# A change to a kernel

A Trainium2 kernel in raw Bass. Each change is traced through the code before it is run; then its result is given, and at the end why.

## The inputs

From the reference program:

~~~python
D_MODEL = 1024
BATCH = 1
SEQ = 512
DEPTH = 2
CHUNK = 64
Q_BLOCK = 128
A_WIDTH = D_MODEL // 2
A_HEADS = 4
A_DK = A_WIDTH // A_HEADS
A_DV = A_WIDTH // A_HEADS
B_WIDTH = D_MODEL - A_WIDTH
B_HEADS = 4
B_HEAD_DIM = B_WIDTH // (2 * B_HEADS)
EVEN_IN = 4 * A_WIDTH + 3 * B_WIDTH
C_HEADS = 16
C_HEAD_DIM = D_MODEL // C_HEADS
ODD_IN = 4 * D_MODEL + C_HEADS
D_FF = -(-8 * D_MODEL // (3 * 256)) * 256
N_EVEN = (DEPTH + 1) // 2
N_ODD = DEPTH // 2
ALPHA = (2 * DEPTH) ** 0.25
BETA = (8 * DEPTH) ** -0.25
MASK_VALUE = -1e30
kernel_name = "hybrid_hgrn2_diffattn_fox_deepnorm"
F32 = jnp.float32
_drawn_inputs = setup_inputs
def setup_inputs(seed: int = 0) -> dict:
    key = jax.random.key(seed)
    ks = jax.random.split(key, 21)
    nrm = lambda k, shape, s: jax.random.normal(k, shape, F32) * s
    d_in = D_MODEL ** -0.5
    return {
        "x": nrm(ks[0], (BATCH, SEQ, D_MODEL), 1.0),
        "even_w_in": nrm(ks[1], (N_EVEN, D_MODEL, EVEN_IN), d_in),
        "even_w_out": nrm(ks[2], (N_EVEN, D_MODEL, D_MODEL), d_in * BETA),
        "hgrn_lb_logits": nrm(ks[3], (N_EVEN, A_WIDTH), 0.1),
        "diff_lq1": nrm(ks[4], (N_EVEN, B_HEAD_DIM), 0.1),
        "diff_lk1": nrm(ks[5], (N_EVEN, B_HEAD_DIM), 0.1),
        "diff_lq2": nrm(ks[6], (N_EVEN, B_HEAD_DIM), 0.1),
        "diff_lk2": nrm(ks[7], (N_EVEN, B_HEAD_DIM), 0.1),
        "hgrn_norm_g": 1.0 + nrm(ks[8], (N_EVEN, A_DV), 0.02),
        "diff_norm_g": 1.0 + nrm(ks[9], (N_EVEN, 2 * B_HEAD_DIM), 0.02),
        "fox_w_in": nrm(ks[10], (N_ODD, D_MODEL, ODD_IN), d_in),
        "fox_w_out": nrm(ks[11], (N_ODD, D_MODEL, D_MODEL), d_in * BETA),
        "fox_b_f": 2.0 + nrm(ks[12], (N_ODD, C_HEADS), 0.1),
        "fox_qnorm_g": 1.0 + nrm(ks[13], (N_ODD, C_HEAD_DIM), 0.02),
        "fox_knorm_g": 1.0 + nrm(ks[14], (N_ODD, C_HEAD_DIM), 0.02),
        "ffn_w1": nrm(ks[15], (DEPTH, D_MODEL, 2 * D_FF), d_in),
        "ffn_w2": nrm(ks[16], (DEPTH, D_FF, D_MODEL), D_FF ** -0.5 * BETA),
        "ln1_g": 1.0 + nrm(ks[17], (DEPTH, D_MODEL), 0.02),
        "ln1_b": nrm(ks[18], (DEPTH, D_MODEL), 0.02),
        "ln2_g": 1.0 + nrm(ks[19], (DEPTH, D_MODEL), 0.02),
        "ln2_b": nrm(ks[20], (DEPTH, D_MODEL), 0.02),
    }
def setup_inputs(seed=0):
    import zlib
    import numpy as np
    out = dict(_drawn_inputs(seed))
    spreads = {}
    factors = {'diff_lq1': 3.054,
     'diff_lk1': 8.0,
     'diff_lq2': 8.0,
     'diff_lk2': 3.491,
     'hgrn_norm_g': 8.0,
     'diff_norm_g': 8.0,
     'fox_b_f': 64.0,
     'fox_qnorm_g': 8.0,
     'fox_knorm_g': 8.0}
    for name, (base, spread) in spreads.items():
        noise = np.random.default_rng([zlib.crc32(name.encode()), seed]).standard_normal(out[name].shape)
        drawn = base * np.exp(spread * noise) if base else spread * noise
        out[name] = __import__('jax').numpy.asarray(drawn.astype(out[name].dtype))
    for name, factor in factors.items():
        out[name] = (out[name] * factor).astype(out[name].dtype)
    return out
~~~

## The kernel

This version passes the check below. Parts that the changes do not touch are left out, as marked.

~~~python
import math
from contextlib import ExitStack
import concourse.bass as bass
from concourse import mybir
F32 = mybir.dt.float32
F32R = mybir.dt.float32r
BF16 = mybir.dt.bfloat16
U16 = mybir.dt.uint16
ALU = mybir.AluOpType
ACT = mybir.ActivationFunctionType
AX_X = mybir.AxisListType.X
P = 128
D = 1024
TS = 512
NT = TS // P
KD = D // P
DEPTH = 2
AH = 4
FH = 16
# ... lines 20 to 23 left out
ALPHA = (2 * DEPTH) ** 0.25
# ... lines 25 to 38 left out
def weight_chunks(w):
# ... lines 40 to 42 left out
    def token_major(stage, m, n0, k0, nk, width=512):
# ... lines 44 to 48 left out
    def tail(l, mixer_out):
# ... lines 50 to 55 left out
        for half in range(2):
            k0 = 0
# ... lines 58 to 88 left out
def build(nc, w, out):
# ... lines 90 to 93 left out
    with ExitStack() as ctx:
# ... lines 95 to 107 left out
        x_res = place("x_res", [NT, D], F32, 4)
        xT_hi = place("xT_hi", [KD, TS], F32R, 4)
        xT_lo = place("xT_lo", [KD, TS], F32R, 4)
# ... lines 111 to 118 left out
        small = place("small", [48], F32, 4)
# ... lines 120 to 145 left out
        junk, e = take("junk", [P], F32, e)
# ... lines 147 to 152 left out
        rows_even, e2 = take("rows_even", [2, D], F32, 3 * AH * TS)
        rows_fox, _ = take("rows_fox", [2, D], F32, 4 * TS)
        assert 2 * D <= 4 * TS and e2 <= 3 * AH * TS + 2 * TS + 3 * P + 20 * P
        rows_ffn, _ = take("rows_ffn", [2, D], F32, 0)
        norm_rows = [rows_even, rows_ffn, rows_fox, rows_ffn]
        qk, e = take("qk", [2, 2, 2, TS], F32, 0)
        v_all, e = take("v_all", [NT, D], F32, e)
# ... lines 160 to 176 left out
        assert top[0] <= nc.sbuf_top, (top[0], nc.sbuf_top)
        banks = ctx.enter_context(nc.psum_tensor("banks", [P, 8, 512], F32))
        psum = [banks[:, b, :] for b in range(8)]
        def sem(name):
            return ctx.enter_context(nc.semaphore(name))
        w_loaded = [sem(f"w_loaded{i}") for i in range(RAW)]
        hi_ready, lo_ready, w_used = sem("hi_ready"), sem("lo_ready"), sem("w_used")
        consts_in, out_done = sem("consts_in"), sem("out_done")
        rows_in = [sem(f"norm{l}_rows_in") for l in range(DEPTH)]
        x_in = [sem(f"x{t}_in") for t in range(NT)]
        lam_in, ident_in = sem("lam_in"), sem("ident_in")
        bank_full = [sem(f"bank{b}_full") for b in range(8)]
        freed = {"act": [sem(f"bank{b}_read_act") for b in range(8)],
                 "dve": [sem(f"bank{b}_read_dve") for b in range(8)]}
        act_step, dve_step = sem("act_step"), sem("dve_step")
        T_hi, T_lo = sem("T_hi"), sem("T_lo")
        S = {}
# ... lines 194 to 200 stand in the diff
              "sq_done", "qsum", "qroot", "qn_done", "qk_done", "v_done", "g_done", "act_free",
              "fmax", "fexp", "fnorm", "fpT_a", "fpT_b", "c_split", "c_in", "o_gated", "o_hi", "o_lo")
        chunk_used = {}
        PAIR = {(t, t): t for t in range(NT)} | {(0, 1): 4, (2, 3): 5, (0, 2): 6, (0, 3): 7, (1, 2): 8, (1, 3): 9}
        uses, bank_count, last = {}, [0] * 8, [None] * 8
        read_count = {"act": [0] * 8, "dve": [0] * 8}
        n_masks = 2 + len(LEVELS)
# ... lines 208 to 220 left out
        lam_loads = [(lam_rows[:, i * HD:(i + 1) * HD], w[n][0:1, :].to_broadcast([P, HD]))
                     for i, n in enumerate(("diff_lq1", "diff_lk1", "diff_lq2", "diff_lk2"))]
# ... lines 223 to 226 left out
        def hi(c, a, n):
            return w_hi[c % RING][:, a:a + n]
        def lo(c, a, n):
            return w_lo[c % RING][:, a:a + n]
# ... lines 231 to 274 left out
        for j, part in enumerate(FOX_PARTS):
# ... lines 276 to 283 left out
        def heads_at(i):
# ... lines 285 to 290 left out
            part, j = "qk".index(stage[3]), int(stage[4])
# ... lines 292 to 331 left out
        def groups_of(c):
            stage = chunks[c][0]
            i = stage_chunks[stage].index(c)
            if stage.startswith("foxg"):
                return [(stage, 0), (stage, 1)]
            if stage in ("a_f", "a_q", "a_g", "b_q", "b_k"):
                return [(stage, 2 * i), (stage, 2 * i + 1)]
            if i % 2 == 1:
                return [(stage, t) for t in range(NT)]
            return []
# ... lines 342 to 358 left out
        def _(pe):
            mm = nc.tensor.matmul
            def open_bank(key, bank, reader):
                if last[bank]:
                    who, count = last[bank]
                    pe.wait_ge(freed[who][bank], count)
                read_count[reader][bank] += 1
                bank_count[bank] += 1
                last[bank] = (reader, read_count[reader][bank])
                uses[key] = (bank, bank_count[bank], reader)
                return psum[bank]
            def close_bank(key, ins):
                ins.then_inc(bank_full[uses[key][0]], 1)
            def used_with_bank(c, key):
                chunk_used[c] = (bank_full[uses[key][0]], uses[key][1])
# ... lines 374 to 380 left out
            def next_gemm_bank():
                gid[0] += 1
                return (gid[0] - 1) % gemm_banks[0]
            def products(acc, l_hi, l_lo, r_hi, r_lo, first, final):
                mm(acc, l_hi, r_lo, start=first, stop=False)
                mm(acc, l_lo, r_hi, start=False, stop=False)
                return mm(acc, l_hi, r_hi, start=False, stop=final)
            def weights_in(c):
                pe.wait_ge(hi_ready, c + 1)
                pe.wait_ge(lo_ready, c + 1)
# ... lines 391 to 405 left out
            def token_chunk(c, reader, src_hi, src_lo, k_base, first, final, width=512, places=None):
                stage, _, size = chunks[c]
                nk = size // width
                weights_in(c)
                for t in range(NT):
                    key = (stage, t) if not isinstance(final, tuple) else (*final, t)
                    if first:
                        open_bank((stage, "acc", t, c), places[t] if places else next_gemm_bank(), reader)
                        acc_bank[t] = uses[(stage, "acc", t, c)]
                    acc = psum[acc_bank[t][0]][:, 0:width]
                    for k in range(nk):
                        tok = slice(t * P, (t + 1) * P)
                        ins = products(acc, src_hi[:, k_base + k, tok], src_lo[:, k_base + k, tok],
                                       hi(c, k * width, width), lo(c, k * width, width),
                                       first and k == 0, bool(final) and k == nk - 1)
                    if final:
                        uses[key] = acc_bank[t]
                        close_bank(key, ins)
                    if t == NT - 1:
                        if final:
                            used_with_bank(c, key)
# ... lines 427 to 429 left out
            acc_bank = [None] * NT
            def columns(stage, reader, src_hi=xT_hi, src_lo=xT_lo, places=None):
                a, b = stage_chunks[stage]
                yield from token_chunk(a, reader, src_hi, src_lo, 0, True, False, places=places)
                yield from token_chunk(b, reader, src_hi, src_lo, 4, False, True)
# ... lines 435 to 437 left out
            def turn_tile(tag, t, src, ready, first_bank, rounds=(0, 1)):
                for r in rounds:
                    if r == rounds[0]:
                        ready()
                    key = (tag, t, r)
                    at_bank = first_bank[r] if isinstance(first_bank, tuple) else first_bank + r - rounds[0]
                    acc = open_bank(key, at_bank, "dve")
                    for j in range(4):
                        f = (4 * r + j) * P
                        ins = nc.tensor.transpose(acc[:, j * P:(j + 1) * P], src[:, t, f:f + P], ident[:, :])
                    close_bank(key, ins)
            def wait_tiles(n):
# ... lines 450 to 457 stand in the diff
            def even_out():
                a, b, c2, d2 = stage_chunks["out0"]
                rest = token_chunk(b, "dve", xT_hi, xT_lo, 4, False, ("out0", 0))
                begun = {}
                accs = (6, 7, 3, 0)
                def turn(t):
                    turn_tile("o0", t, o_even, lambda: pe.wait_ge(S["o_ready"], t + 1), 2, (1,))
                def begin(t):
                    open_bank(("out0", 1, "acc", t), accs[t], "dve")
                    begun[t] = uses[("out0", 1, "acc", t)]
                    weights_in(c2)
                    tok = slice(t * P, (t + 1) * P)
                    for k in range(4):
                        ins = products(psum[accs[t]][:, :], o_hi_e[:, k, tok], o_lo_e[:, k, tok],
                                       hi(c2, k * 512, 512), lo(c2, k * 512, 512), k == 0, False)
                    if t == NT - 1:
                        used_alone(c2, ins)
                def first(t):
                    pe.wait_ge(S["od_hi"], t + 1)
                    pe.wait_ge(S["od_lo"], t + 1)
                    next(rest)
                src = [(c2, o_hi_e, o_lo_e, 0), (d2, xT_hi, xT_lo, 4)]
                def second(t):
                    acc_bank[t] = begun[t]
# ... lines 482 to 509 left out
            def out_tiles(l, first, src, turn_banks):
                parts = range(len(src))
                def second(t):
                    open_bank((f"out{l}", 1, "acc", t), (2, 3, 0, 1)[t], "dve")
                    acc_bank[t] = uses[(f"out{l}", 1, "acc", t)]
                    tail_tile((f"out{l}", 1), t, src, parts, True)
# ... lines 516 to 533 left out
            def fox_out():
                a, b, c2, d2 = stage_chunks["out1"]
                drain(first_out[1])
                rest = token_chunk(b, "dve", xT_hi, xT_lo, 4, False, ("out1", 0))
                def first(t):
                    pe.wait_ge(S["o_hi"], PAIRS - 1 + t + 1)
                    pe.wait_ge(S["o_lo"], PAIRS - 1 + t + 1)
                    next(rest)
                out_tiles(1, first, [(c2, o_hi4, o_lo4, 0), (d2, xT_hi, xT_lo, 4)], ((4, 5), (2, 3), (6, 7), (4, 5)))
            def tail_tile(name, t, parts, which, start=False):
                key = (*name, t)
                acc = psum[acc_bank[t][0]][:, :]
                tok = slice(t * P, (t + 1) * P)
                for n in which:
                    c, src_hi, src_lo, k0 = parts[n]
# ... lines 549 to 554 stand in the diff
                                       start and n == 0 and k == 0, n == len(parts) - 1 and k == nk - 1)
                    if n == len(parts) - 1:
                        uses[key] = acc_bank[t]
                        close_bank(key, ins)
                        if t == NT - 1:
                            used_with_bank(c, key)
                    elif t == NT - 1:
                        used_alone(c, ins)
            def down_tiles(l, parts):
                tile = lambda t, which: tail_tile((f"down{l}", 1), t, parts, which)
                if l == 1:
                    for t in range(NT):
                        tile(t, range(3))
# ... lines 568 to 583 left out
            def up_product(l, j, half):
                c = chunk_at(f"up{l}", j)
                weights_in(c)
                if half == 0:
                    wait_tiles(turned_tiles[0] + NT // 2)
                tok = slice(half * (TS // 2), (half + 1) * (TS // 2))
                for part in range(2):
                    key = (f"up{l}", j, part)
                    if half == 0:
                        open_bank(key, next_gemm_bank(), "act" if part == 0 else "dve")
                    acc = psum[uses[key][0]][:, tok]
                    for k in range(KD):
                        a = part * KD * P + k * P
                        ins = products(acc, hi(c, a, P), lo(c, a, P), xT_hi[:, k, tok], xT_lo[:, k, tok],
# ... lines 598 to 602 left out
            def swiglu(l):
# ... lines 604 to 606 left out
                for j, c in enumerate(stage_chunks[f"up{l}"]):
# ... lines 608 to 610 left out
                    for part in range(2):
                        key = (f"up{l}", j, part)
                        acc = open_bank(key, next_gemm_bank(), "act" if part == 0 else "dve")
                        for k in range(KD):
                            a = part * KD * P + k * P
                            ins = products(acc[:, :], hi(c, a, P), lo(c, a, P), xT_hi[:, k, :],
                                           xT_lo[:, k, :], k == 0, k == KD - 1)
                        close_bank(key, ins)
                    used_with_bank(c, key)
                cs = stage_chunks[f"down{l}"]
                k0 = 0
                for i in range(6):
                    pe.wait_ge(S["h_lo"], l * NF + k0 + chunks[cs[i]][2] // 512)
                    drain(token_chunk(cs[i], "dve", hT_hi, hT_lo, k0, i == 0, (f"down{l}", 0) if i == 5 else False))
                    k0 += chunks[cs[i]][2] // 512
                k0 = 0
                for i in range(6, 9):
                    drain(token_chunk(cs[i], "dve", hT_hi, hT_lo, k0, i == 6, False))
                    k0 += chunks[cs[i]][2] // 512
                parts = []
                for i in range(9, 12):
                    parts.append((cs[i], hT_hi, hT_lo, k0))
                    k0 += chunks[cs[i]][2] // 512
                down_tiles(l, parts)
            running = {}
            def fox_start(i):
                c = chunk_at("fox_f")
                if i == 0:
# ... lines 639 to 641 left out
                    running["foxq0"] = token_chunk(q0, "act", xT_hi, xT_lo, 0, True, True, 256, (0, 1, 5, 6))
# ... lines 643 to 645 left out
                weights_in(c)
                acc = open_bank("fox_f", 4, "dve")
                for half in range(2):
                    if half == 1:
                        wait_tiles(turned_tiles[0] + NT)
                    tok = slice(half * (TS // 2), (half + 1) * (TS // 2))
                    for k in range(KD):
                        ins = products(acc[0:FH, tok], hi(c, k * FH, FH), lo(c, k * FH, FH), xT_hi[:, k, tok],
                                       xT_lo[:, k, tok], k == 0, k == KD - 1)
# ... lines 655 to 681 stand in the diff
            def unit_products(u):
                kind, h, n = units[u]
                if kind in MM:
                    acc = open_bank(("unit", u), 4 + nth((*MM, "value"), u) % 4, "dve")
                    pe.wait_ge(S["decayed"], nth(MM, u) + 1)
                k, q = kT[:, h, :], qT[:, h, :]
                if kind == "diag":
                    for t in range(NT):
                        tok = slice(t * P, (t + 1) * P)
                        ins = mm(acc[:, tok], k[:, tok], q[:, tok], start=True, stop=True)
                if kind == "level":
                    z = 2 ** n
                    for t in range(NT):
                        tok = slice(t * P, (t + 1) * P)
                        ins = mm(halves(acc[:, tok], z)[:, :, 1, :], k[:, tok], halves(q[:, tok], z)[:, :, 1, :],
                                 start=True, stop=True)
                if kind == "near":
                    for i, t in enumerate((0, 2)):
# ... lines 700 to 705 left out
                if kind in MM:
                    close_bank(("unit", u), ins)
                if kind == "value":
                    acc = open_bank(("value", h), 4 + nth((*MM, "value"), u) % 4, "act")
# ... lines 710 to 715 left out
                    close_bank(("value", h), ins)
# ... lines 717 to 736 left out
            def turn_gated(h):
                pe.wait_ge(S["oe_normed"], NT)
# ... lines 739 to 752 left out
            for s in range(N + 2):
# ... lines 754 to 778 left out
                if s >= N - 2:
                    if s == N - 2:
                        pe.wait_ge(S["oe_hi"], AH)
                        pe.wait_ge(S["oe_lo"], AH)
# ... lines 783 to 825 left out
            def pair_values(u):
# ... lines 827 to 835 left out
                tok = slice(i * P, (i + 1) * P)
# ... lines 837 to 843 left out
            for i, (piece, s) in enumerate(fox_steps):
                if piece and i >= 2:
                    stage = chunks[piece[0]][0]
                    if stage not in running:
                        if stage == "foxk0":
                            running[stage] = token_chunk(piece[0], "act", xT_hi, xT_lo, 0, True, True, 256, (7, 2, 0, 1))
# ... lines 850 to 853 left out
                        else:
                            running[stage] = token_chunk(piece[0], "act", xT_hi, xT_lo, 0, True, True, 256)
# ... lines 856 to 858 left out
                if s is None:
                    continue
# ... lines 861 to 876 left out
        @block.sync
        def _(sp):
            def load(c, which=slice(None)):
                if c >= RAW:
                    sp.wait_ge(lo_ready, c - RAW + 1)
                for off, src, a, b in chunks[c][1][which]:
                    dst = w_raw[c % RAW][:, off:off + a * b].rearrange("p (a b) -> p a b", a=a)
                    first = c == 0 and off == 0
# ... lines 885 to 893 stand in the diff
                sp.dma_start(dst, src).then_inc(consts_in, 16)
            for dst, src in lam_loads:
                sp.dma_start(dst, src).then_inc(lam_in, 16)
            def ffn_rows(l):
                sp.wait_ge(*chunk_used[stage_chunks[f"down{l}"][6]])
                for i, name in enumerate(("ln2_g", "ln2_b")):
                    sp.dma_start(rows_ffn[:, i, :], w[name][l:l + 1, :].to_broadcast([P, D])).then_inc(rows_in[l], 16)
            for c in range(2, len(chunks)):
                if c == stage_chunks["down0"][-1] + 1:
                    ffn_rows(0)
                for l in range(DEPTH):
                    if c == chunk_at(("out0", "up1")[l]):
                        if l == 0:
                            sp.wait_ge(S["act_free"], 1)
                            sp.wait_ge(S["ms_done"], AH)
                        else:
                            sp.wait_ge(S["fexp"], F_UNITS)
                        for i, name in enumerate(("ln1_g", "ln1_b")):
                            sp.dma_start(norm_rows[2 * l][:, i, :], w[name][l:l + 1, :].to_broadcast([P, D])
                                         ).then_inc(rows_in[l], 16)
                if c == chunk_at("foxk1"):
                    sp.wait_ge(S["c_split"], 1)
                    for k in range(3):
                        sp.dma_start(c_rows[k * FH:(k + 1) * FH, :], c_parts[0:FH, k, :]).then_inc(S["c_in"], 16)
                load(c)
            ffn_rows(1)
            o = out[0].rearrange("(t p) d -> p t d", p=P)
            for t in range(NT - 1):
                sp.wait_ge(S["norm_done"], 3 * NT + t + 1)
                sp.dma_start(o[:, t, :], x_res[:, t, :]).then_inc(out_done, 16)
            sp.wait_ge(S["norm_done"], 4 * NT)
            sp.dma_start(o[:, NT - 1, 0:D // 2], x_res[:, NT - 1, 0:D // 2]).then_inc(out_done, 16)
            sp.wait_ge(out_done, 16 * (NT + 1))
        @block.gpsimd
        def _(pool):
            for c, (_, _, size) in enumerate(chunks):
# ... lines 930 to 933 left out
                for a in range(0, size, 512):
# ... lines 935 to 938 left out
                    if c == 0 and a == 0:
                        pool.wait_ge(S["first_hi"], 1)
# ... lines 941 to 944 left out
                    if c == 0 and a + n < size:
                        ins.then_inc(S["first_lo"], 1)
                ins.then_inc(lo_ready, 1)
        def reader_of(eng, counts):
            def full(key):
                bank, n, _ = uses[key]
                eng.wait_ge(bank_full[bank], n)
                return psum[bank]
            def chain(ins, s):
                ins.then_inc(s, 1)
                counts[id(s)] = counts.get(id(s), 0) + 1
                eng.wait_ge(s, counts[id(s)])
            return full, chain
        @block.scalar
        def _(act):
            counts = {}
            full, chain = reader_of(act, counts)
            step = lambda ins: chain(ins, act_step)
            release = lambda ins, key: chain(ins, freed["act"][uses[key][0]])
# ... lines 964 to 966 left out
            need = []
            for c, (_, loads, _) in enumerate(chunks):
                loaded[c % RAW] += 16 * (len(loads) if c else 1)
                need.append(loaded[c % RAW])
            def hi_upto(n):
                while rounded[0] < min(n, len(chunks)):
                    c = rounded[0]
                    act.wait_ge(w_loaded[c % RAW], need[c])
# ... lines 975 to 979 left out
            def split_hi(tag, t, rounds=(0, 1)):
                for r in rounds:
                    acc = full((tag, t, r))
                    dst = xT_hi[:, 4 * r:4 * r + 4, t * P:(t + 1) * P]
                    src = acc[:, :].rearrange("p (k n) -> p k n", k=4)
                    if tag == "o0":
                        chain(fn(dst, src, ACT.Copy, scale=gains[:, 1:2]), S["od_hi"])
                    else:
                        chain(fn(dst, src, ACT.Copy), T_hi)
            def root(dst, src, arg_sem, n, done, scale=1.0, bias=0.0):
                act.wait_ge(arg_sem, n)
                step(fn(dst, src, ACT.Ln, scale=scale, bias=bias))
                chain(fn(dst, dst, ACT.Exp, scale=-0.5), done)
            def evac(key, dst, src_fn, func=ACT.Copy, scale=1.0):
                acc = full(key)
                release(fn(dst, src_fn(acc), func, scale=scale), key)
            whole = lambda acc: acc[:, :]
# ... lines 997 to 1008 stand in the diff
            chain(fn(small[:, 16:20], small[:, 16:20], ACT.Exp), S["lam_exp"])
            def projected(stage, dst, func):
                for h in range(AH):
                    hi_upto(stage_chunks[stage][h // 2] + 3)
                    evac((stage, h), dst[:, h, :], whole, func)
            projected("a_f", kT, ACT.Sigmoid)
            act.sem_inc(S["sig_done"], 1)
# ... lines 1016 to 1018 left out
            def unit_act(u):
                kind, h, n = units[u]
                if kind == "value":
                    acc = full(("value", h))
                    release(fn(o_even[:, :, h * P:(h + 1) * P], acc[:, :].rearrange("p (t n) -> p t n", t=NT),
                               ACT.Copy), ("value", h))
                    for t in range(NT):
                        chain(fn(junk[:, :], o_even[:, t, h * P:(h + 1) * P], ACT.Square,
                                 accum_out=stats[:, t, h:h + 1]), S["ms_done"] if t == NT - 1 else act_step)
            due = []
            for kind, a, b in even_seq:
                if kind == "unit":
                    unit_act(a)
                    continue
                for key in due:
# ... lines 1034 to 1036 left out
                    release(fn(dst[:, key[1], :], full(key), ACT.Copy, scale=HD ** -0.5 if key[0] == "b_q" else 1.0), key)
# ... lines 1038 to 1040 left out
                g = groups_of(a)
# ... lines 1042 to 1051 left out
            for s in range(N + 4):
# ... lines 1053 to 1062 left out
                if h is not None:
                    act.wait_ge(S["oe_z"], h + 1)
# ... lines 1065 to 1151 left out
            def swiglu_act(l):
                for j, c in enumerate(stage_chunks[f"up{l}"]):
# ... lines 1154 to 1156 left out
                    act.sem_inc(S["silu_done"], 1)
                    hi_upto(c + 3)
                    if j >= 1:
                        act.wait_ge(S["h_mul"], l * NF + j)
                        chain(fn(hT_hi[:, j - 1, :], h_buf(j - 1), ACT.Copy), S["h_hi"])
                act.wait_ge(S["h_mul"], l * NF + NF)
# ... lines 1163 to 1185 left out
            for i, (piece, s) in enumerate(fox_steps):
# ... lines 1187 to 1193 left out
                if heads_at(i - 1):
                    part, j, t, n = heads_at(i - 1)
# ... lines 1196 to 1255 left out
                if s is not None and s >= F_UNITS - 1:
                    t = s - (F_UNITS - 1)
                    out_hi(PAIRS - 1, slice(t * P, (t + 1) * P), t)
# ... lines 1259 to 1262 left out
            act.wait_ge(S["norm_done"], 4 * NT + 1)
            nc.scalar.dma_start(o[:, NT - 1, D // 2:D], x_res[:, NT - 1, D // 2:D]).then_inc(out_done, 16)
        @block.vector
        def _(dve):
            counts = {}
            full, chain = reader_of(dve, counts)
            step = lambda ins: chain(ins, dve_step)
            release = lambda ins, key: chain(ins, freed["dve"][uses[key][0]])
            v = nc.vector
            tt, ts, stt = v.tensor_tensor, v.tensor_scalar, v.scalar_tensor_tensor
            split = [0]
            def split_lo(tag, t, rounds=(0, 1)):
                for r in rounds:
                    split[0] += 1
                    acc = full((tag, t, r))
                    dve.wait_ge(T_hi, split[0])
                    tok = slice(t * P, (t + 1) * P)
                    dst = xT_lo[:, 4 * r:4 * r + 4, tok]
                    high = xT_hi[:, 4 * r:4 * r + 4, tok].bitcast(F32)
                    src = acc[:, :].rearrange("p (k n) -> p k n", k=4)
                    release(tt(dst, src, high, ALU.subtract), (tag, t, r))
                    dve.sem_inc(T_lo, 1)
            def split_mixed(t):
                acc = full(("o0", t, 1))
                dve.wait_ge(S["od_hi"], t + 1)
                tok = slice(t * P, (t + 1) * P)
                ins = stt(xT_lo[:, 4:8, tok], acc[:, :].rearrange("p (k n) -> p k n", k=4), gains[:, 1:2],
                          xT_hi[:, 4:8, tok].bitcast(F32), ALU.mult, ALU.subtract)
                release(ins, ("o0", t, 1))
                dve.sem_inc(S["od_lo"], 1)
            def refine(r, var, tmp):
                step(tt(tmp, r, r, ALU.mult))
# ... lines 1295 to 1302 stand in the diff
            step(v.tensor_copy(ident_bf[:, :], ident[:, :]))
            step(v.memset(eps_ln[:, 0:1], 1e-5))
            step(v.memset(eps_ln[:, 1:2], 1e-6))
            step(v.tensor_copy(fox_mask[:, :], masks_f32[:, 0, :]))
            step(v.tensor_copy(diff_mask[:, :], masks_f32[:, 1, :]))
            step(v.tensor_copy(level_mask[:, :, :], masks_f32[:, 2:n_masks, :]))
            lam4 = lam_rows.rearrange("p (a b) -> p a b", a=4)
            for m in range(2):
                dots = bv[:, 3, (4 + m) * HD:(5 + m) * HD]
                step(tt(dots, lam4[:, 2 * m, :], lam4[:, 2 * m + 1, :], ALU.mult))
                step(v.tensor_reduce(small[:, m:m + 1], dots, AX_X, ALU.add))
            lg = gains[:, 8:12]
            step(tt(small[:, 16:20], lg, lg, ALU.subtract))
# ... lines 1316 to 1318 left out
            for half in (slice(0, 3 * FH), slice(HD, HD + 3 * FH)):
                one = [ident_bf[half, half.start + k * FH:half.start + (k + 1) * FH] for k in range(3)]
                step(tt(pick[half, :], one[0], one[1], ALU.add))
                step(tt(pick[half, :], pick[half, :], one[2], ALU.add))
            dve.sem_inc(S["lam_arg"], 1)
            dve.wait_ge(S["lam_exp"], 2)
            step(tt(small[:, 2:3], small[:, 1:2], small[:, 0:1], ALU.subtract))
            step(ts(small[:, 2:3], small[:, 2:3], -LAM_INIT, None, ALU.add))
            step(v.reciprocal(small[:, 20:24], small[:, 16:20]))
            step(tt(small[:, 16:20], small[:, 16:20], small[:, 20:24], ALU.mult))
            step(tt(small[:, 8:12], small[:, 16:20], small[:, 16:20], ALU.subtract))
            step(ts(small[:, 12:16], small[:, 8:12], -1.0, 1.0, ALU.mult, ALU.add))
            dve.wait_ge(S["sig_done"], 1)
            for h in range(AH):
                step(ts(fT[:, h, :], kT[:, h, :], small[:, 12 + h:13 + h], small[:, 8 + h:9 + h], ALU.mult, ALU.add))
                step(ts(kT[:, h, :], fT[:, h, :], -1.0, 1.0, ALU.mult, ALU.add))
            def multiplied(kind, h, n=0):
                bank, cnt, _ = uses[("unit", unit_of(kind, h, n))]
# ... lines 1337 to 1388 left out
            def head_roots(n):
                total, r, tmp = stats[:, :, 0:4], stats[:, :, 8:12], stats[:, :, 16:20]
                dve.wait_ge(S["root_ready"], n)
# ... lines 1392 to 1405 left out
            for s in range(N + 4):
# ... lines 1407 to 1416 left out
                if h is not None:
                    dve.wait_ge(S["gate_done"], h + 1)
                    y = a_gate[:, h, :]
                    release(stt(y, y, 1.0, full(("a_g", h))[:, :], ALU.add, ALU.mult), ("a_g", h))
                u = s - 4
                if 0 <= u < N:
# ... lines 1423 to 1426 left out
                    release(ts(o, full(key)[:, 0:P], stats[:, i, 13:14], None, ALU.mult), key)
                if 1 <= s <= N:
# ... lines 1429 to 1432 left out
                    inv, part = stats[:, u % NT, 13:15], stats[:, u % NT, 15:16]
                    step(v.reciprocal(inv, small[:, c:c + 2]))
                    step(stt(part, inv[:, 1:2], small[:, 2:3], small[:, c:c + 1], ALU.mult, ALU.mult))
                    a, b = p_map[:, u % 3, 0, 0:n], p_map[:, u % 3, 1, 0:n]
                    chain(stt(a, b, part, a, ALU.mult, ALU.add), S["mix_done"])
                if s == 0:
                    head_roots(1)
                if s < NT:
                    norm_heads(s, 0, S["oe_normed"])
                h = gate_of(s, 2)
                if h is not None:
                    dve.wait_ge(S["oe_hi"], h + 1)
                    chain(tt(o_lo_e[:, h, :], a_gate[:, h, :], o_hi_e[:, h, :].bitcast(F32), ALU.subtract),
                          S["oe_lo"])
                h = gate_of(s, 1)
                if h is not None:
                    y = a_gate[:, h, :]
                    release(stt(y, full(("oe", h))[:, :], gains[:, 0:1], y, ALU.mult, ALU.mult), ("oe", h))
                    dve.sem_inc(S["oe_z"], 1)
            head_roots(2)
            for t in range(3):
                norm_heads(t, 1, S["o_ready"])
            def add_left(key, t, half):
# ... lines 1456 to 1465 stand in the diff
                step(stt(xs, xs, st[:, 12:13], gain, ALU.subtract, ALU.mult))
                dve.wait_ge(S["ln_done"], n * NT + t + 1)
                r, tmp = st[:, 14:15], st[:, 15:16]
                step(stt(tmp, st[:, 13:14], 1e-5, r, ALU.add, ALU.mult))
                step(stt(tmp, tmp, -0.5, r, ALU.mult, ALU.mult))
                step(stt(r, tmp, 1.5, r, ALU.add, ALU.mult))
                if tag == "n2_1" and t == NT - 1:
                    for cols in (slice(0, D // 2), slice(D // 2, D)):
                        chain(stt(xs[:, cols], xs[:, cols], r, bias[:, cols], ALU.mult, ALU.add), S["norm_done"])
                    return
                chain(stt(xs, xs, r, bias, ALU.mult, ALU.add), S["norm_done"])
            def mixer_tail(l):
# ... lines 1478 to 1481 left out
                add_left((*name, 0, 0), 0, 0)
                norm_tile(tag, name, 2 * l, 0)
                add_left((*name, 0, 1), 1, 0)
                norm_tile(tag, name, 2 * l, 1)
                split_lo(tag, 0)
                add_left((*name, 0, 2), 2, 0)
                split_lo(tag, 1)
                add_left((*name, 0, 3), 3, 0)
                norm_tile(tag, name, 2 * l, 2)
                norm_tile(tag, name, 2 * l, 3)
                split_lo(tag, 2)
                split_lo(tag, 3)
            def even_tail():
                tag, name = "n1_0", ("out0",)
                split_mixed(0)
                norm_heads(3, 1, S["o_ready"])
                split_mixed(1)
                add_left((*name, 0, 0), 0, 0)
                norm_tile(tag, name, 0, 0)
                split_mixed(2)
                add_left((*name, 0, 1), 1, 0)
                split_mixed(3)
                norm_tile(tag, name, 0, 1)
                split_lo(tag, 0)
                add_left((*name, 0, 2), 2, 0)
                norm_tile(tag, name, 0, 2)
                split_lo(tag, 1)
                add_left((*name, 0, 3), 3, 0)
                norm_tile(tag, name, 0, 3)
                split_lo(tag, 2)
                split_lo(tag, 3)
            def swiglu_dve(l):
                for j in range(NF):
                    dve.wait_ge(S["silu_done"], l * NF + j + 1)
                    if j >= 2:
                        dve.wait_ge(S["h_hi"], l * NF + j - 1)
                    acc = full((f"up{l}", j, 1))
                    release(tt(h_buf(j), silu_buf(j), acc[:, :], ALU.mult), (f"up{l}", j, 1))
                    dve.sem_inc(S["h_mul"], 1)
                    if j >= 1:
                        lo_h(l, j - 1)
# ... lines 1523 to 1528 stand in the diff
                        split_lo("n2_0", t - 1)
                if l == 0:
                    split_lo("n2_0", NT - 1)
            def lo_h(l, j):
                dve.wait_ge(S["h_hi"], l * NF + j + 1)
                chain(tt(hT_lo[:, j, :], h_buf(j), hT_hi[:, j, :].bitcast(F32), ALU.subtract), S["h_lo"])
            mixer_tail(0)
            swiglu_dve(0)
            def square_sums(part, j, t, n):
                dve.wait_ge(S["sq_done"], n + 1)
                m = fox_ms[:, n % 2, :, :]
                chain(v.tensor_reduce(m[:, 0, :], sq[:, n % 2, :].rearrange("p (h d) -> p h d", h=4), AX_X, ALU.add),
                      S["qsum"])
            def fox_heads(part, j, t, n):
# ... lines 1543 to 1545 left out
                step(stt(tmp, r, -0.5 / HD, r, ALU.mult, ALU.mult))
                step(stt(tmp, total, HD * 1e-6, tmp, ALU.add, ALU.mult))
                step(stt(r, tmp, 1.5, r, ALU.add, ALU.mult))
                if n >= 3:
                    full(("heads", n - 3))
                chain(tt(qn[:, n % 3, :].rearrange("p (h d) -> p h d", h=4),
                         q_raw[:, n % 2, :].rearrange("p (h d) -> p h d", h=4),
                         m[:, 1, :].unsqueeze(2).to_broadcast([P, 4, HD]), ALU.mult), S["qn_done"])
            def out_gate(f, src, tok=slice(0, TS)):
                dve.wait_ge(S["g_done"], f + 1)
                return stt(oT[:, f, tok], gT[:, f % 2, tok], 1.0, src, ALU.add, ALU.mult)
            def out_lo(f, tok=slice(0, TS), n=0):
                dve.wait_ge(S["o_hi"], f + n + 1)
                high = o_hi4[:, f, tok] if f < 4 else xT_hi[:, f, tok]
                dst = o_lo4[:, f, tok] if f < 4 else xT_lo[:, f, tok]
                chain(stt(dst, oT[:, f, tok], 0.5, high.bitcast(F32), ALU.mult, ALU.subtract), S["o_lo"])
            for i, (piece, s) in enumerate(fox_steps):
# ... lines 1563 to 1571 left out
                if i == 2 * NT + 2:
                    dve.wait_ge(S["f_ln"], 1)
                    step(v.tensor_tensor_scan(z, z, e, 0.0, ALU.add, ALU.subtract))
                    parts = [c_parts[0:FH, k, :] for k in range(3)]
# ... lines 1576 to 1612 left out
                if s is not None and s >= 3:
# ... lines 1614 to 1616 left out
                    if pair == PAIRS - 1:
                        tok = slice(t * P, (t + 1) * P)
# ... lines 1619 to 1680 left out
~~~

## The check

Each version is built for the chip and then run in the instruction-level simulator with its race detector on. The run must end, and the outputs must be finite and agree with the reference within bounds. A version can fail by a data race, a semaphore race, a deadlock, NaN or inf, wrong values, a read of memory that it has not written, or a refusal by the build. The simulator fills memory that was never written with NaN and refuses most reads of bytes that still belong to an earlier tile. The race detector takes semaphore waits and drains, with what follows from them, as order. Queue order serves between TensorE's matmuls and transposes, except in the row-tile case below; on another engine it does not order a compute instruction's write after an earlier compute instruction's read, whatever the distance. It also counts as data races, when nothing orders them, two engines on one PSUM bank and 32-partition quadrant, reads included; two matmuls from different row tiles of one tiling mode into one bank and quadrant; and two Pool instructions in which different Q7 cores both read or both write the same 16 partitions, the cores being counted from each operand's start partition. A wait on an engine's compute instruction covers its earlier compute instructions. Most reads of SBUF or PSUM bytes last written under another tensor's name are refused, padding included.

## Change 1, to the kernel above

~~~diff
--- before.py
+++ after.py
@@ -194,7 +194,7 @@
         def named(*names):
             for n in names:
                 S[n] = sem(n)
-        named("norm_done", "o_ready", "first_in", "first_hi", "first_lo", "oe_normed", "oe_z", "oe_hi", "oe_lo", "od_hi", "od_lo", "var_ready", "root_ready", "silu_done", "h_hi", "h_lo", "h_mul",
+        named("last_quarter", "norm_done", "o_ready", "first_in", "first_hi", "first_lo", "oe_normed", "oe_z", "oe_hi", "oe_lo", "od_hi", "od_lo", "var_ready", "root_ready", "silu_done", "h_hi", "h_lo", "h_mul",
               "sig_done", "q_done", "gate_done", "i_done", "bq_done", "bk_done", "bv_done", "ln_arg",
               "ln_done", "decayed", "merge_done", "ms_done", "max_done",
               "exp_done", "mix_done", "pT_done", "lam_arg", "lam_exp", "f_arg", "f_ln", "logf_done",
@@ -450,8 +450,12 @@
                 pe.wait_ge(T_hi, 2 * n)
                 pe.wait_ge(T_lo, 2 * n)
             pe.wait_ge(ident_in, 16)
-            for t in range(NT):
-                turn_tile("x", t, x_res, lambda: pe.wait_ge(x_in[t], 16), 2 * t)
+            x_banks = ((4, 6), (5, 7), (2, 3), (4, 5))
+            def turn_x(t, rounds=(0, 1)):
+                need = 16 * (rounds[-1] + 1) if t < 2 else 16
+                turn_tile("x", t, x_res, lambda: pe.wait_ge(x_in[t], need), x_banks[t], rounds)
+            turn_x(0, (0,))
+            turn_x(1, (0,))
             turned_tiles = [NT]
             def turn_normed(tag, step, t, bank):
                 turn_tile(tag, t, x_res, lambda: pe.wait_ge(S["norm_done"], step * NT + t + 1), bank)
@@ -549,6 +553,18 @@
                     if t == 0:
                         weights_in(c)
                     nk = chunks[c][2] // 512
+                    if name == ("down1", 1) and t == NT - 1 and n == len(parts) - 1:
+                        for q in range(2):
+                            for k in range(nk):
+                                a = k * 512 + 256 * q
+                                ins = products(acc[:, 256 * q:256 * (q + 1)], src_hi[:, k0 + k, tok],
+                                               src_lo[:, k0 + k, tok], hi(c, a, 256), lo(c, a, 256), False, k == nk - 1)
+                            if q == 0:
+                                ins.then_inc(S["last_quarter"], 1)
+                        uses[key] = acc_bank[t]
+                        close_bank(key, ins)
+                        used_with_bank(c, key)
+                        continue
                     for k in range(nk):
                         ins = products(acc, src_hi[:, k0 + k, tok], src_lo[:, k0 + k, tok],
                                        hi(c, k * 512, 512), lo(c, k * 512, 512),
@@ -655,27 +671,42 @@
                 close_bank("fox_f", ins)
                 used_with_bank(c, "fox_f")
             def opening_chunk(c):
-                for part in range(2):
+                keys = groups_of(c)
+                for key in keys:
+                    open_bank(key, next_gemm_bank(), "act")
+                def quarter(j, part, k0, nk=KD // 2):
                     tok = slice(part * (TS // 2), (part + 1) * (TS // 2))
-                    for j, key in enumerate(groups_of(c)):
-                        if part == 0:
-                            open_bank(key, next_gemm_bank(), "act")
-                        acc = psum[uses[key][0]][:, tok]
-                        for k in range(KD):
-                            if j == 0 and k % 4 == 0:
-                                pe.wait_ge(T_hi, 4 * part + 3 + k // 4)
-                                pe.wait_ge(T_lo, 4 * part + 3 + k // 4)
-                            if part == 0 and j == 0 and k in (0, 2, 4):
-                                pe.wait_ge(S["first_lo"], k // 2 + 1)
-                            if part == 0 and j == 0 and k == 6:
-                                weights_in(c)
-                            a = k * 256 + j * P
-                            ins = products(acc, hi(c, a, P), lo(c, a, P), xT_hi[:, k, tok], xT_lo[:, k, tok],
-                                           k == 0, k == KD - 1)
-                        if part == 1:
-                            close_bank(key, ins)
-                            if j == 1:
-                                used_with_bank(c, key)
+                    acc = psum[uses[keys[j]][0]][:, tok]
+                    for k in range(k0, k0 + nk):
+                        if part == 0 and j == 0 and k in (0, 2, 4):
+                            pe.wait_ge(S["first_lo"], k // 2 + 1)
+                        if part == 0 and j == 0 and k == 6:
+                            weights_in(c)
+                        a = k * 256 + j * P
+                        ins = products(acc, hi(c, a, P), lo(c, a, P), xT_hi[:, k, tok], xT_lo[:, k, tok],
+                                       k == 0, k == KD - 1)
+                    return ins
+                def split_parts(n):
+                    pe.wait_ge(T_hi, n)
+                    pe.wait_ge(T_lo, n)
+                split_parts(2)
+                quarter(0, 0, 0)
+                turn_x(0, (1,))
+                turn_x(1, (1,))
+                quarter(1, 0, 0)
+                split_parts(4)
+                quarter(0, 0, 4)
+                turn_x(2)
+                turn_x(3)
+                quarter(1, 0, 4)
+                for j, key in enumerate(keys):
+                    if j == 0:
+                        split_parts(7)
+                    quarter(j, 1, 0)
+                    if j == 0:
+                        split_parts(8)
+                    close_bank(key, quarter(j, 1, 4))
+                used_with_bank(c, keys[1])
             opening_chunk(stage_chunks["a_f"][0])
             for c in stage_chunks["a_f"][1:] + stage_chunks["a_q"]:
                 drain(feature_chunk(c, "act"))
@@ -885,9 +916,12 @@
                     sp.dma_start(dst, src).then_inc(S["first_in"] if first else w_loaded[c % RAW], 16)
             sp.dma_start(ident[:, :], w["c_ident"]).then_inc(ident_in, 16)
             x = w["x"][0].rearrange("(t p) d -> p t d", p=P)
-            for t in range(NT):
-                if t < 2:
-                    load(0, slice(t, t + 1))
+            load(0, slice(0, 1))
+            for cols in (slice(0, D // 2), slice(D // 2, D)):
+                for t in range(2):
+                    sp.dma_start(x_res[:, t, cols], x[:, t, cols]).then_inc(x_in[t], 16)
+            load(0, slice(1, 2))
+            for t in range(2, NT):
                 sp.dma_start(x_res[:, t, :], x[:, t, :]).then_inc(x_in[t], 16)
             load(1)
             for dst, src in consts:
@@ -997,12 +1031,15 @@
             half = SLOT // 2
             act.wait_ge(S["first_in"], 16)
             chain(fn(w_hi[0][:, 0:half], w_raw[0][:, 0:half], ACT.Copy), S["first_hi"])
-            split_hi("x", 0)
+            split_hi("x", 0, (0,))
+            split_hi("x", 1, (0,))
             act.wait_ge(w_loaded[0], 16)
             chain(fn(w_hi[0][:, half:SLOT], w_raw[0][:, half:SLOT], ACT.Copy), hi_ready)
             rounded[0] = 1
-            for t in range(1, NT):
-                split_hi("x", t)
+            split_hi("x", 0, (1,))
+            split_hi("x", 1, (1,))
+            split_hi("x", 2)
+            split_hi("x", 3)
             hi_upto(3)
             act.wait_ge(S["lam_arg"], 1)
             chain(fn(small[:, 0:2], small[:, 0:2], ACT.Exp), S["lam_exp"])
@@ -1295,8 +1332,11 @@
                 step(tt(tmp, tmp, var, ALU.mult))
                 step(ts(tmp, tmp, -0.5, 1.5, ALU.mult, ALU.add))
                 step(tt(r, r, tmp, ALU.mult))
-            for t in range(NT):
-                split_lo("x", t)
+            for r in range(2):
+                for t in range(2):
+                    split_lo("x", t, (r,))
+            split_lo("x", 2)
+            split_lo("x", 3)
             dve.wait_ge(ident_in, 16)
             dve.wait_ge(consts_in, 16 * N_CONSTS)
             dve.wait_ge(lam_in, 16 * len(lam_loads))
@@ -1456,10 +1496,28 @@
                 xs = x_res[:, t, half * 512:(half + 1) * 512]
                 release(stt(xs, xs, ALPHA, full(key)[:, :], ALU.mult, ALU.add), key)
                 step(v.bn_stats(stats[:, t, 6 * half:6 * half + 6], xs))
+            def add_last(key, t):
+                for q in range(2):
+                    if q == 0:
+                        dve.wait_ge(S["last_quarter"], 1)
+                    else:
+                        full(key)
+                    xs = x_res[:, t, 512 + 256 * q:768 + 256 * q]
+                    left = psum[uses[key][0]][:, 256 * q:256 * (q + 1)]
+                    ins = stt(xs, xs, ALPHA, left, ALU.mult, ALU.add)
+                    if q == 0:
+                        step(ins)
+                    else:
+                        release(ins, key)
+                    step(v.bn_stats(junk[:, 12 + 6 * q:18 + 6 * q], xs))
             def norm_tile(tag, name, n, t):
-                add_left((*name, 1, t), t, 1)
                 st = stats[:, t, :]
-                chain(v.bn_aggr(st[:, 12:14], st[:, 0:12]), S["ln_arg"])
+                if tag == "n2_1" and t == NT - 1:
+                    add_last((*name, 1, t), t)
+                    chain(v.bn_aggr(st[:, 12:14], junk[:, 0:24]), S["ln_arg"])
+                else:
+                    add_left((*name, 1, t), t, 1)
+                    chain(v.bn_aggr(st[:, 12:14], st[:, 0:12]), S["ln_arg"])
                 dve.wait_ge(rows_in[n // 2], 32 * (n % 2 + 1))
                 gain, bias = (norm_rows[n][:, i, :] for i in range(2))
                 xs = x_res[:, t, :]
@@ -1523,6 +1581,9 @@
                 lo_h(l, NF - 1)
                 for t in range(NT):
                     add_left((f"down{l}", 0, t), t, 0)
+                if l == 1:
+                    for q in range(2):
+                        step(v.bn_stats(junk[:, 6 * q:6 * q + 6], x_res[:, NT - 1, 256 * q:256 * (q + 1)]))
                 for t in range(NT):
                     norm_tile(f"n2_{l}", (f"down{l}",), 2 * l + 1, t)
                     if l == 0 and t >= 1:
~~~

### Trace

1. The hunks, in order.
- H1: new semaphore `last_quarter`.
- H2: PE opening transposes use `x_banks = ((4, 6), (5, 7), (2, 3), (4, 5))`; `turn_x` waits `x_in[t] >= 16` for round 0 and `>= 32` for round 1 when t < 2; only (0, r0) and (1, r0) are issued up front.
- H3: `tail_tile` for `("down1", 1)`, t = 3, last part: two 256-column halves of `acc`, `last_quarter` incremented after q = 0.
- H4: `opening_chunk` opens both banks first, interleaves `quarter` calls with the remaining `turn_x`, waits `T_hi`/`T_lo` at 2, 4, 7, 8.
- H5: SP splits the loads of x tiles 0 and 1 into column halves, both halves incrementing `x_in[t]` by 16.
- H6: ACT order of `split_hi`: (0,r0), (1,r0), chunk 0 second half, (0,r1), (1,r1), tile 2, tile 3.
- H7: DVE `split_lo` in the same order.
- H8: `add_last` reads the bank in two halves; `bn_stats` into `junk[:, 12:24]`; `bn_aggr` over `junk[:, 0:24]`.
- H9: two `bn_stats` into `junk[:, 0:12]` for l = 1.

2. H5 with H2: `x_in[0]` and `x_in[1]`. SP issues, with no wait between them: `load(0, slice(0, 1))`, then x tile 0 cols 0:512 (`x_in[0]` +16), tile 1 cols 0:512 (`x_in[1]` +16), tile 0 cols 512:1024 (`x_in[0]` +16), tile 1 cols 512:1024 (`x_in[1]` +16). So two DMAs are in flight on one semaphore. PE `turn_x(0, (0,))` has `rounds[-1] = 0`, `need = 16`, and runs `pe.wait_ge(x_in[0], 16)` before transposing `x_res[:, 0, 0:512]`. Can the value 16 be reached by something other than the first DMA? The Trainium skill, DMA: Bandwidth & Descriptors, states that completion is not FIFO per issuing engine, and that with two DMAs in flight on one semaphore the later one's early engine completions can fill the count before the earlier one has landed. The SP code holds no `wait_ge` between the two halves. The wait for 16 can therefore be met by the left half, the right half, or a mix. That is a wait that different increments can meet, a semaphore race, on the first PE data wait of the kernel; the same holds for `x_in[1]`. The read of `x_res[:, 0, 0:512]` is then unordered against its DMA as a consequence. The round 1 wait, `need = 32`, is the full total and is sound. Tiles 2 and 3 keep one DMA and `need = 16`.

3. H2 bank choice in `turn_tile`. With a tuple, `at_bank = first_bank[r]`. Uses: (0,r0) bank 4, (1,r0) bank 5, (0,r1) bank 6, (1,r1) bank 7, (2,r0) bank 2, (2,r1) bank 3, (3,r0) bank 4, (3,r1) bank 5. Banks 4 and 5 are reused; `open_bank` waits `freed["dve"][4] >= 1`, which the `release` in `split_lo("x", 0, (0,))` gives, and that DVE read follows `dve.wait_ge(T_hi, 1)`, so ACT's read is also done. The two accumulators come from `next_gemm_bank()`; the initial `gid` and `gemm_banks` lines are left out. If they give 0 and 1, no turn bank overlaps an open group.

4. H4, H6, H7: counts of `T_hi` and `T_lo`. ACT increments in order: 1 (0,r0), 2 (1,r0), 3 (0,r1), 4 (1,r1), 5 (2,r0), 6 (2,r1), 7 (3,r0), 8 (3,r1). DVE `split[0]` follows the same order, so each `dve.wait_ge(T_hi, split[0])` names the matching ACT copy and the two engines never share a bank at once. `quarter(0, 0, 0)` reads k 0..3, tokens 0:256: needs 2, given by `split_parts(2)`. `quarter(0, 0, 4)` reads k 4..7: needs 4. Part 1, k 0..3 needs (2,r0) and (3,r0): 7; k 4..7 needs 8. The total stays 8, equal to `wait_tiles(NT)` = 2·4. These counts agree.

5. H4 weights and cycles. In `quarter(0, 0, 0)`, k = 0 waits `first_lo >= 1`, k = 2 waits 2; `quarter(1, 0, 0)` reads `a = k*256 + 128` for k ≤ 3, inside columns 0:1024, already covered. `quarter(0, 0, 4)` waits `first_lo >= 3` at k = 4 and `weights_in` at k = 6. Does ACT block on PE here? ACT's `hi_ready` copy needs only `w_loaded[0]`, then `split_hi("x", 0, (1,))` needs PE's `turn_x(0, (1,))`, issued after `quarter(0, 0, 0)`, which needs only `first_hi` work and T counts of 2. The Pool's waits in lines 930 to 944 are partly left out. No cycle shows in the printed lines.

6. H4 accumulation bits. Each accumulator bank gets `start=True` at k = 0 of part 0, and again at k = 0 of part 1 after part 0 has finished k = 7 (`quarter(1, 0, 4)` precedes the final loop). The interleaved transposes write banks 6, 7, 2, 3, 4, 5, other banks than the accumulators under the assumption of step 3. Part 1's start clears bits, not part 0's data.

7. H3 with H8: `last_quarter`. PE increments it on the last matmul of q = 0 and goes straight on to q = 1 matmuls into `acc[:, 256:512]` of the same bank, with no wait on DVE. DVE runs `dve.wait_ge(S["last_quarter"], 1)` and then `stt(xs, xs, ALPHA, left, ...)` reads `psum[bank][:, 0:256]`, all 128 partitions. Does anything keep these apart? Only the q = 1 read has `full(key)`. The Trainium skill, PSUM — Partial Sum Buffer, states that two engines on one bank and quadrant collide even at disjoint columns. So the q = 0 read races the q = 1 writes: a PSUM bank conflict, at the very end of the kernel. The start flag is `False` and earlier parts set the bits over all 512 columns.

8. H8, H9: `junk`. `junk` is `[P]` wide, 128 columns, so 0:24 is in bounds. Columns 0:12 are written by H9, 12:24 by `add_last`, each under the name `junk` and each followed by `step`, before `bn_aggr` reads them. ACT's earlier `Square` writes into `junk` ended before `ms_done`, long before, and DVE work since then follows from later ACT semaphores. Whether `junk`'s offset is shared with a region live during the second FFN is decided in lines left out. Four equal groups of 256 columns keep the aggregate right. `norm_done` counts are untouched.

9. H1 adds one semaphore; the total stays far below 256.

10. Weighing. At least two faults show in the printed lines. The shared `x_in[t]` with a wait at 16 of 32 (step 2) is met at the start of the run, on every schedule, since nothing orders the two increments. The PSUM conflict on `last_quarter` (step 7) lies at the end. The first could be reported as an unordered read of `x_res`, but the wait itself comes before the read. The forecast is a semaphore race at `pe.wait_ge(x_in[0], 16)`, with a data race as the next most likely label.

Verdict before the run: it fails with a semaphore race (chance of passing: 3 in 100).

### Result

The version failed with a semaphore race.

~~~text
SemaphoreRace: PE (I-112) waits for semaphore $109 x0_in >= 16, which can be met by SP (I-8020) (incremented it to 16) and also by SP (I-8022) (incremented it to 32): on hardware the wait may pass after either.
~~~

## Trying a fix

Step 2 found this: SP I-8020 and I-8022 both raise x0_in, to 16 and 32, while PE I-112 waits for 16. The right halves need their own semaphores. Step 7's bank conflict needs a separate bank; step 8's unsettled junk space is likely reused, so small serves instead.

~~~diff
--- before.py
+++ after.py
@@ -185,4 +185,5 @@
         rows_in = [sem(f"norm{l}_rows_in") for l in range(DEPTH)]
         x_in = [sem(f"x{t}_in") for t in range(NT)]
+        x_right = [sem(f"x{t}_right_in") for t in range(2)]
         lam_in, ident_in = sem("lam_in"), sem("ident_in")
         bank_full = [sem(f"bank{b}_full") for b in range(8)]
@@ -195,5 +196,5 @@
             for n in names:
                 S[n] = sem(n)
-        named("last_quarter", "norm_done", "o_ready", "first_in", "first_hi", "first_lo", "oe_normed", "oe_z", "oe_hi", "oe_lo", "od_hi", "od_lo", "var_ready", "root_ready", "silu_done", "h_hi", "h_lo", "h_mul",
+        named("norm_done", "o_ready", "first_in", "first_hi", "first_lo", "oe_normed", "oe_z", "oe_hi", "oe_lo", "od_hi", "od_lo", "var_ready", "root_ready", "silu_done", "h_hi", "h_lo", "h_mul",
               "sig_done", "q_done", "gate_done", "i_done", "bq_done", "bk_done", "bv_done", "ln_arg",
               "ln_done", "decayed", "merge_done", "ms_done", "max_done",
@@ -453,6 +454,6 @@
             x_banks = ((4, 6), (5, 7), (2, 3), (4, 5))
             def turn_x(t, rounds=(0, 1)):
-                need = 16 * (rounds[-1] + 1) if t < 2 else 16
-                turn_tile("x", t, x_res, lambda: pe.wait_ge(x_in[t], need), x_banks[t], rounds)
+                arrived = x_right[t] if t < 2 and rounds[0] == 1 else x_in[t]
+                turn_tile("x", t, x_res, lambda: pe.wait_ge(arrived, 16), x_banks[t], rounds)
             turn_x(0, (0,))
             turn_x(1, (0,))
@@ -555,14 +556,18 @@
                     nk = chunks[c][2] // 512
                     if name == ("down1", 1) and t == NT - 1 and n == len(parts) - 1:
-                        for q in range(2):
-                            for k in range(nk):
-                                a = k * 512 + 256 * q
-                                ins = products(acc[:, 256 * q:256 * (q + 1)], src_hi[:, k0 + k, tok],
-                                               src_lo[:, k0 + k, tok], hi(c, a, 256), lo(c, a, 256), False, k == nk - 1)
-                            if q == 0:
-                                ins.then_inc(S["last_quarter"], 1)
+                        for k in range(nk):
+                            wide = 512 if k == nk - 1 else 256
+                            ins = products(acc[:, 0:wide], src_hi[:, k0 + k, tok], src_lo[:, k0 + k, tok],
+                                           hi(c, k * 512, wide), lo(c, k * 512, wide), False, k == nk - 1)
                         uses[key] = acc_bank[t]
                         close_bank(key, ins)
-                        used_with_bank(c, key)
+                        rest = (*key, "rest")
+                        acc = open_bank(rest, next_gemm_bank(), "dve")
+                        for k in range(nk - 1):
+                            a = k * 512 + 256
+                            ins = products(acc[:, 0:256], src_hi[:, k0 + k, tok], src_lo[:, k0 + k, tok],
+                                           hi(c, a, 256), lo(c, a, 256), k == 0, k == nk - 2)
+                        close_bank(rest, ins)
+                        used_with_bank(c, rest)
                         continue
                     for k in range(nk):
@@ -918,7 +923,7 @@
             x = w["x"][0].rearrange("(t p) d -> p t d", p=P)
             load(0, slice(0, 1))
-            for cols in (slice(0, D // 2), slice(D // 2, D)):
+            for cols, arrived in ((slice(0, D // 2), x_in), (slice(D // 2, D), x_right)):
                 for t in range(2):
-                    sp.dma_start(x_res[:, t, cols], x[:, t, cols]).then_inc(x_in[t], 16)
+                    sp.dma_start(x_res[:, t, cols], x[:, t, cols]).then_inc(arrived[t], 16)
             load(0, slice(1, 2))
             for t in range(2, NT):
@@ -1498,22 +1503,16 @@
                 step(v.bn_stats(stats[:, t, 6 * half:6 * half + 6], xs))
             def add_last(key, t):
-                for q in range(2):
-                    if q == 0:
-                        dve.wait_ge(S["last_quarter"], 1)
-                    else:
-                        full(key)
-                    xs = x_res[:, t, 512 + 256 * q:768 + 256 * q]
-                    left = psum[uses[key][0]][:, 256 * q:256 * (q + 1)]
-                    ins = stt(xs, xs, ALPHA, left, ALU.mult, ALU.add)
-                    if q == 0:
-                        step(ins)
-                    else:
-                        release(ins, key)
-                    step(v.bn_stats(junk[:, 12 + 6 * q:18 + 6 * q], xs))
+                xs = x_res[:, t, 512:1024]
+                release(stt(xs, xs, ALPHA, full(key)[:, :], ALU.mult, ALU.add), key)
+                step(v.bn_stats(small[:, 12:18], x_res[:, t, 512:768]))
+                rest = (*key, "rest")
+                xs = x_res[:, t, 768:1024]
+                release(tt(xs, xs, full(rest)[:, 0:256], ALU.add), rest)
+                step(v.bn_stats(small[:, 18:24], xs))
             def norm_tile(tag, name, n, t):
                 st = stats[:, t, :]
                 if tag == "n2_1" and t == NT - 1:
                     add_last((*name, 1, t), t)
-                    chain(v.bn_aggr(st[:, 12:14], junk[:, 0:24]), S["ln_arg"])
+                    chain(v.bn_aggr(st[:, 12:14], small[:, 0:24]), S["ln_arg"])
                 else:
                     add_left((*name, 1, t), t, 1)
@@ -1584,5 +1583,5 @@
                 if l == 1:
                     for q in range(2):
-                        step(v.bn_stats(junk[:, 6 * q:6 * q + 6], x_res[:, NT - 1, 256 * q:256 * (q + 1)]))
+                        step(v.bn_stats(small[:, 6 * q:6 * q + 6], x_res[:, NT - 1, 256 * q:256 * (q + 1)]))
                 for t in range(NT):
                     norm_tile(f"n2_{l}", (f"down{l}",), 2 * l + 1, t)
~~~

Each x half now has a semaphore of one increment. At the tail PE closes the old bank before DVE reads it and puts the remaining right-hand products in another bank, opened behind its last reader. The new bank needs a last chunk of at least two k blocks, likely 2 of 22. Bank rotation and the start banks of opening_chunk rest on left-out lines. These risks are modest, so a pass is likely. Chance of passing: 80 in 100.

The patched version passed the check.

The run confirms the patched version as a whole, though not on a chip. It cures the fault: each wait on `x_in` or `x_right` is the full count of one DMA. The try calls a semaphore per half and a separate bank needed, but both are choices: a round 0 wait for the full 32, or an SP wait for 16 before the right half is issued, would also cure the race, and a first DVE read behind `full(key)` would also keep the engines apart. The new bank, and `small` in place of `junk`, were not tested alone; the latter rests on a guess at left-out lines. The patch gives up part of the tail's overlap: PE's last right-hand k block now precedes DVE's first read.

## Why change 1 failed

A wait for less than the full total of a semaphore shared by two DMAs in flight can pass before the earlier DMA has landed, because the later one's engine completions fill the count. The message reports that the wait for 16 may pass after either DMA's increment; the way the count fills is from the Trainium skill, DMA: Bandwidth & Descriptors. In the original kernel each `x_in[t]` had one DMA, so 16 was the full total. A chip could be harmed too: the transposes of `x_res[:, 0, 0:512]` could read stale bytes (not run).

The trace in hindsight. Step 2 decided it, though its "first PE data wait" overlooks `pe.wait_ge(ident_in, 16)`, which comes before it. Step 5's "needs only `w_loaded[0]`" leaves out the two round 0 `split_hi` calls in front of that copy, which need PE's first two transposes; PE issues those before `opening_chunk`, so no cycle follows. Steps 3 and 6 rested on the left-out `gid` and `gemm_banks` lines, step 5 on left-out Pool waits, step 8 on the unseen placement of `junk`. The patched version keeps `x_banks`, so the bank doubt of steps 3 and 6 likely closes for the check. The second fault, step 7's bank conflict behind `last_quarter`, was not reported before the patch removed it, so the runs neither confirm nor refute it. Step 8's doubt about `junk` also stays open, since the patch moved those statistics to `small`.

To carry over. When one load is split into several DMAs, check every wait on its semaphore: a wait below the full total, with more than one of those DMAs in flight, does not say which part landed. Give each part that is consumed separately its own semaphore, wait for the full total, or order the later DMA's increment after the wait or after the increments that the wait counts.
